# A change to a kernel

A Trainium2 kernel in raw Bass. Each change is traced through the code before it is run; then its result is given, and at the end why.

## The inputs

From the reference program:

~~~python
D_MODEL = 1024
BATCH = 1
SEQ = 512
DEPTH = 2
GRID_W = 64
CTX_LEN = 256
N_MIXERS = 2
N_GLA_LAYERS = (DEPTH + 1) // 2
N_MLA_LAYERS = DEPTH // 2
EPS = 1e-6
GLA_HEADS = 4
GLA_DK = D_MODEL // 2 // GLA_HEADS
GLA_DV = D_MODEL // GLA_HEADS
GLA_GATE_RANK = 16
GLA_GATE_NORMALIZER = 16.0
GLA_CHUNK = 64
GLA_IN = 2 * GLA_HEADS * GLA_DK + 2 * GLA_HEADS * GLA_DV
MLA_HEADS = 8
MLA_NOPE = 128
MLA_ROPE = 64
MLA_QK = MLA_NOPE + MLA_ROPE
MLA_V = 128
MLA_Q_RANK = 384
MLA_KV_RANK = 256
MLA_DOWN = MLA_Q_RANK + MLA_KV_RANK + MLA_ROPE
ROPE_THETA = 10000.0
ROPE_FREQS = MLA_ROPE // 4
Q_BLOCK = 128
D_FF = 2816
CONV_W = 3
CHUNK = 64
HEAD_DIM = 64
H_A = 8
LEFT_CHUNKS = 8
REL_MAX = 256
H_B = 4
H_C = 8
H_IDX = 4
D_IDX = 64
TOPK_MAX = 256
H_X = 4
MEM_LEN = 256
D_FF_2 = -(-8 * D_MODEL // (3 * 256)) * 256
QB = 128
W_A = H_A * HEAD_DIM
W_B = H_B * 2 * HEAD_DIM
W_C = H_C * HEAD_DIM
N_IN = 3 * W_A + 3 * W_B + 3 * W_C + H_IDX * D_IDX + D_IDX + H_IDX + 3 * D_MODEL
def setup_inputs(seed=0):
    out = dict(first_inputs(seed))
    for name, value in second_inputs(seed + 1).items():
        if name != "x":
            out[name + "_2"] = value
    return out
def setup_inputs(seed=0):
    import zlib
    import numpy as np
    out = dict(_drawn_inputs(seed))
    spreads = {}
    factors = {'gla_gate_b': 3.245,
     'gla_out_norm': 3.416,
     'mla_q_lora_norm': 8.0,
     'mla_kv_lora_norm': 3.79,
     'mla_q_norm': 8.0,
     'mla_k_norm': 8.0,
     'ffn_conv_b': 3.058,
     'norm_cross_2': 6.989,
     'mem_norm_2': 4.821}
    for name, (base, spread) in spreads.items():
        noise = np.random.default_rng([zlib.crc32(name.encode()), seed]).standard_normal(out[name].shape)
        drawn = base * np.exp(spread * noise) if base else spread * noise
        out[name] = __import__('jax').numpy.asarray(drawn.astype(out[name].dtype))
    for name, factor in factors.items():
        out[name] = (out[name] * factor).astype(out[name].dtype)
    return out
~~~

## The kernel

This version passes the check below. Parts that the changes do not touch are left out, as marked.

~~~python
import math
from contextlib import ExitStack
import numpy as np
import concourse.bass as bass
from concourse import mybir
F32 = mybir.dt.float32
F32R = mybir.dt.float32r
ALU = mybir.AluOpType
ACT = mybir.ActivationFunctionType
AXX = mybir.AxisListType.X
P = 128
D = 1024
DT = D // P
CTX, SEQ = 256, 512
TOK = CTX + SEQ
BANK = 512
# ... lines 17 to 19 left out
ALL = [(0, CTX), (CTX, SEQ)]
MAIN = [(CTX, SEQ)]
FF = 2816
FT = FF // P
# ... lines 24 to 30 left out
SLOTS = 4
SPLITS = 2
STAGE = 14756
GROUP = 3
# ... lines 35 to 77 left out
        self.at = {}
        self.bank = {}
        self.chunk = {}
def build(nc, io, counts):
    known = counts.known
    ctx = ExitStack()
    with ctx:
        def sb(name, shape):
            return ctx.enter_context(nc.sbuf_tensor(name, shape, F32))
        X = sb("X", [P, DT, TOK])
        ring = sb("ring", [P, SLOTS, SLOT])
        vec = sb("vec", [P, NVEC])
# ... lines 90 to 95 stand in the diff
        spare = sb("spare", [P, 2, BANK])
        ada_rows = spare
        under = sb("under", [P, 2 * SPLITS * SLOT])
# ... lines 99 to 140 left out
        pe_done = ctx.enter_context(nc.semaphore("pe_done"))
        act_done = ctx.enter_context(nc.semaphore("act_done"))
        dve_done = ctx.enter_context(nc.semaphore("dve_done"))
        slot_loaded = [ctx.enter_context(nc.semaphore(f"slot_loaded_{i}")) for i in range(SLOTS)]
# ... lines 145 to 149 left out
        def mark(e, *keys):
            counts.n[e] = counts.n.get(e, 0) + 1
            for k in keys:
                counts.at.setdefault(k, {})[e] = counts.n[e]
            return 1
        def at(key, e=None):
            if known is None:
                return 1
            if e is None:
                (n,) = known.at[key].values()
                return n
            return known.at[key].get(e, 0)
# ... lines 162 to 164 left out
            eng.wait_ge(act_done, at(("end", name), "act"))
            eng.wait_ge(dve_done, at(("end", name), "dve"))
# ... lines 167 to 172 stand in the diff
        def pieces(key, w, a, b, split=False, width=256):
            for i, c0 in enumerate(range(a, b, width)):
                piece((key, i), [(0, cols(w, c0, min(c0 + width, b)))], split)
        def weights_list():
            def ada(l, c):
                pieces(("ada", l, c), io["w_ada"][l], 512 * c, 512 * c + 512)
# ... lines 179 to 181 left out
            for h in range(GLA_H):
                piece((("gla_in", h), 0), [(0, cols(g_in, h * 128, h * 128 + 128)),
                                           (128, cols(g_in, 512 + h * 128, 640 + h * 128))])
                piece((("gla_in", h), 1), [(0, cols(g_in, 1024 + h * 256, 1280 + h * 256))])
                ada(0, 4 + 2 * h)
                ada(0, 5 + 2 * h)
# ... lines 188 to 213 stand in the diff
            piece(("mla_down", 2), [(0, cols(dn, 512, pe0 + ROPE)), (192, cols(dn, pe0, pe0 + ROPE))], True)
            for g in range(4):
                piece(("mla_uq", g), [(0, cols(io["mla_w_uq"][0], 384 * g, 384 * g + 384))])
# ... lines 217 to 223 stand in the diff
                piece(("idx", l, 1), [(0, cols(w, 4864, 4928)), (64, cols(w, 4864, 4932))], True)
                for b in (0, 2, 1):
# ... lines 226 to 228 left out
                for b, c in GATE_ORDER:
                    u = ("w_up_a_2", "w_up_b_2", "w_up_c_2")[b]
                    for i in range(2):
                        g0 = 4608 + 324 + 1024 * b + 512 * c + 256 * i
                        piece((("gate", l, b, c), i), [(0, cols(w, g0, g0 + 256))], True)
                        if i == 0:
                            piece(("mixup", l, b, c), [(0, cols(io[u][l], 512 * c, 512 * c + 512))])
                pieces(("mixout", l), io["w_out_2"][l], 0, D)
# ... lines 237 to 244 stand in the diff
        for i, (key, parts, split) in enumerate(plan):
            loads[i % SLOTS] += 16 * len(parts)
            where[key] = (i, loads[i % SLOTS])
# ... lines 248 to 258 left out
        def raw_slot(key):
            kt, width = piece_shape(key)
            return ring[:, where[key][0] % SLOTS, 0:kt * width]
        def weights(key):
            i, n = where[key]
            nc.tensor.wait_ge(slot_loaded[i % SLOTS], n)
# ... lines 265 to 268 left out
        def split_act(k):
# ... lines 270 to 275 left out
            nc.scalar.wait_ge(slot_loaded[i % SLOTS], n)
            nc.scalar.copy(split_slot(key, WH), raw_slot(key)).then_inc(act_done, mark("act", ("rounded", k)))
        def split_dve(k):
# ... lines 279 to 282 left out
            nc.vector.tensor_tensor(split_slot(key, WL), raw_slot(key), split_slot(key, WH).bitcast(F32),
                                    ALU.subtract).then_inc(dve_done, mark("dve", ("split", k), used(key)))
# ... lines 285 to 290 left out
        def used(key):
            return ("slot_used", where[key][0])
        bank_user = [None] * 8
        turn = [0]
        def take(key, bank=None):
            if bank is None:
                bank = turn[0] % 6
                turn[0] += 1
            counts.bank[key] = bank
            if bank_user[bank] is not None:
                if by_act := at(("free", bank_user[bank]), "act"):
                    nc.tensor.wait_ge(act_done, by_act)
                if by_dve := at(("free", bank_user[bank]), "dve"):
                    nc.tensor.wait_ge(dve_done, by_dve)
            bank_user[bank] = key
            return ps[:, bank, :]
# ... lines 307 to 386 left out
            return late_tiles if spec[0] == "n0f" else (NF, NR)
# ... lines 388 to 398 left out
        def square_act(spec, i):
            key, groups, gains, shifts = spec
            n, t0, tn = residual_tiles(spec)[i]
# ... lines 402 to 409 stand in the diff
            key, groups, gains, shifts = spec
# ... lines 411 to 416 left out
            m.then_inc(pe_done, mark("pe", ("hsq_read", key, i), ("hms", key, t0)))
        def hr_act(spec, t0, tn):
            key = spec[0]
            r = norm_buffers(spec)[1][:, t0:t0 + tn]
            nc.scalar.wait_ge(pe_done, at(("hms", key, t0)))
            nc.scalar.activation(r, bank_of(("hms", key, t0))[:, 0:tn], ACT.Ln, bias=eps[:, :]).then_inc(
# ... lines 423 to 425 left out
        def hnorm_act(spec, between=lambda i: None):
# ... lines 427 to 437 left out
        def hnorm_dve(spec, between=lambda i: None):
# ... lines 439 to 453 left out
            for i, (k, t0, tn) in enumerate(tiles):
# ... lines 455 to 461 left out
                nc.vector.scalar_tensor_tensor(norm_buffers(spec)[0][:, i % 3, 0:tn], X[:, k, t0:t0 + tn], gains(k, 0 if t0 else 1),
                                               norm_buffers(spec)[1][:, t0:t0 + tn], ALU.mult, ALU.mult).then_inc(
# ... lines 464 to 483 left out
        def hs(k, t0, tn, main=False):
# ... lines 485 to 489 left out
        def ada_pe(l, c, bank=None):
            out = take(("ada", l, c), bank)
            for i in range(2):
                w = weights((("ada", l, c), i))
                for k in range(DT):
                    j = 32 * (k % 4)
                    m = nc.tensor.matmul(out[j:j + 32, 256 * i:256 * i + 256], cond[:, k, :], w[:, k, :],
                                         start=(k < 4), stop=(k >= DT - 4))
                m.then_inc(pe_done, mark("pe", ("ada", l, c), used((("ada", l, c), i))))
        def ada_turn_pe(l, c, bank=None):
            nc.tensor.wait_ge(act_done, at(("ada_rows", l, c)))
            out = take(("ada_turned", l, c), bank)
            for j in range(4):
                m = nc.tensor.matmul(out[:, 2 * j:2 * j + 2], ada_rows[:, c % 2, 128 * j:128 * j + 128], sel[:, :],
                                     start=True, stop=True)
            m.then_inc(pe_done, mark("pe", ("ada_turned", l, c)))
        def ada_act(l, c):
            nc.scalar.wait_ge(pe_done, at(("ada", l, c)))
            if c >= 2:
# ... lines 509 to 514 stand in the diff
                m = nc.vector.tensor_tensor(
                    modv[:, l, 4 * c:4 * c + 4, s],
                    bank_of(("ada_turned", l, c))[:, 0:8].rearrange("p (j s) -> p j s", s=2)[:, :, s],
                    v("b_ada", 48 * l + 4 * c, 4), ALU.add)
                m.then_inc(dve_done, mark("dve", ("mod", l, c), ("free", ("ada_turned", l, c))))
        def gains_dve(l, which):
            for c in range(2 + 6 * which, 4 + 6 * which):
                nc.vector.wait_ge(dve_done, at(("mod", l, c)))
            for s in range(2):
                nc.vector.scalar_tensor_tensor(
                    gain[:, l, which, s, :], modv[:, l, 8 + 24 * which:16 + 24 * which, s], 1.0,
                    v(("norm_mix", "norm_ffn")[which], 8 * l, 8), ALU.add, ALU.mult).then_inc(dve_done, mark("dve", ("gain", l, which)))
        def residual_pe(key, act_in, groups, spec, chunks=None, passes=None):
            done = 0
            for name, tokens in passes or [(key, groups)]:
                for ck, n0, nn in chunks or [((name, i), 2 * i, 2) for i in range(DT // 2)]:
                    w = weights(ck)
                    kt = w.shape[1]
                    for j in range(nn):
                        for t0, tn in tokens:
                            out = take((key, "out", n0 + j, t0))[:, 0:tn]
                            m = mms(out, [(w[:, k, 128 * j:128 * j + 128], act_in(k, t0, tn)) for k in range(kt)])
                            m.then_inc(pe_done, mark("pe", (key, "out", n0 + j, t0), used(ck)))
# ... lines 538 to 543 left out
        def residual_act(spec, split=None, before=4):
# ... lines 545 to 557 left out
        def residual_dve(key, groups, g, spec, split=None, before=4):
# ... lines 559 to 580 left out
        def start_pool():
            nc.gpsimd.dma_start(vec[:, :], io["vec"]).then_inc(consts_loaded, 16)
            nc.gpsimd.dma_start(mats[:, :, :], io["mats"]).then_inc(consts_loaded, 16)
            nc.gpsimd.dma_start(X[:, :, :], io["xT"]).then_inc(x_loaded, 16)
            w1 = gla_buf()["w1"]
            w2 = gla_buf()["w2"]
            for d in range(2):
                nc.gpsimd.dma_start(w1[:, d], io["gla_gate_w1"][0, d].rearrange("(t p) r -> p t r", p=P)
                                    ).then_inc(stage_loaded, 16)
                nc.gpsimd.dma_start(w2[0:16, d], io["gla_gate_w2"][0, d]).then_inc(stage_loaded, 16)
# ... lines 591 to 601 left out
        def start_act():
            nc.scalar.wait_ge(consts_loaded, 32)
            nc.scalar.wait_ge(dve_done, at(("cond0",)))
            for s, name in enumerate(("c", "c_ctx")):
                nc.scalar.activation(cond[:, :, s], v(name, 0, 8), ACT.Silu).then_inc(act_done, mark("act", ("cond",)))
            for c in range(4):
                ada_act(0, c)
        def start_pe():
            nc.tensor.wait_ge(consts_loaded, 32)
            nc.tensor.wait_ge(act_done, at(("cond",)))
            nc.tensor.wait_ge(dve_done, at(("sel", 3)))
            for c in range(4):
                ada_pe(0, c)
                if c:
                    ada_turn_pe(0, c - 1)
# ... lines 617 to 622 stand in the diff
            for j in range(1, 4):
                nc.vector.wait_ge(dve_done, at(("sel", j - 1)))
                nc.vector.tensor_tensor(sel[:, :], sel[:, :], mat("ident")[:, 32 * j:32 * j + 2], ALU.add).then_inc(
# ... lines 626 to 684 left out
        def proj_pe(h, what, i):
            p = h % 2
            if what in ("q", "k"):
# ... lines 688 to 692 left out
                m.then_inc(pe_done, mark("pe", (what, h, t0), used((("gla_in", h), 0))))
# ... lines 694 to 699 left out
            elif what == "v":
# ... lines 701 to 703 left out
                m.then_inc(pe_done, mark("pe", ("v", h, i), used((("gla_in", h), 1))))
# ... lines 705 to 774 left out
        def proj_dve(h, what, i):
            p = h % 2
            E = gb["E", i] if what != "ada" else None
            if what == "min":
                if h >= 2:
                    nc.vector.wait_ge(pe_done, at(("o", h - 2, 5)))
                for t0, tn in ALL:
                    nc.vector.wait_ge(act_done, at(("abs", h, i)))
                    nc.vector.tensor_scalar(gb["KI", i, p][:, t0:t0 + tn], bank_of(("g", h, i, t0))[:, 0:tn],
                                            v("gate_b", 4 * i + h), 0.0, ALU.add, ALU.min).then_inc(
                                                dve_done, mark("dve", ("minz", h, i), ("free", ("g", h, i, t0))))
            elif what == "B":
# ... lines 787 to 792 left out
                nc.vector.tensor_tensor_scan(o, gb["reset"], g, 0.0, ALU.mult, ALU.add).then_inc(dve_done, mark("dve", ("B", h, i)))
            elif what == "QD":
                nc.vector.wait_ge(act_done, at(("E1", h, i)))
                nc.vector.wait_ge(act_done, at(("qs", h)))
                nc.vector.tensor_tensor(gb["QD", i, p], gb["Q"], E, ALU.mult).then_inc(dve_done, mark("dve", ("QD0", h, i)))
                nc.vector.tensor_copy(gb["EL", i, p], chunks(E)[:, :, LAST[i]]).then_inc(dve_done, mark("dve", ("QD", h, i)))
            elif what == "KI":
                B = gb["B", i, p]
                nc.vector.wait_ge(act_done, at(("E2", h, i)))
                nc.vector.wait_ge(act_done, at(("ks", h)))
                nc.vector.tensor_tensor(gb["KI", i, p], gb["K"], E, ALU.mult).then_inc(dve_done, mark("dve", ("KI", h, i)))
# ... lines 804 to 806 left out
            elif what == "KS":
                nc.vector.wait_ge(act_done, at(("E3", h, i)))
                nc.vector.tensor_tensor(E, gb["K"], E, ALU.mult).then_inc(dve_done, mark("dve", ("KS", h, i)))
# ... lines 810 to 854 left out
        def mask_gla_dve(h, s):
            for d in range(2):
# ... lines 857 to 861 left out
                nc.vector.tensor_tensor(gb["A", d][:, s % 2, :], bank_of(("a", h, s))[:, 128 * d:128 * d + 128],
                                        mat(("mask_fwd", "mask_bwd")[d]), ALU.mult).then_inc(
                                            dve_done, mark("dve", ("A", h, s, d), ("free", ("a", h, s))))
        def state_gla_dve(h, s):
# ... lines 866 to 871 left out
            for i in range(2):
                for d in range(2):
# ... lines 874 to 876 left out
                    if n < 11:
# ... lines 878 to 883 left out
                        nc.vector.scalar_tensor_tensor(
                            gb["S", d][:, (n + 1) % 3, :], gb["S", d][:, n % 3, :], gb["EL", d, p][:, c:c + 1],
                            bank_of(("kv", h, s, c % 2))[:, 256 * d:256 * d + 256], ALU.mult, ALU.add).then_inc(
                                dve_done, mark("dve", ("S", h, n + 1, d), ("free", ("kv", h, s, c % 2))))
        def output_gla_dve(h, s):
            for d in range(2):
# ... lines 890 to 895 left out
                else:
                    nc.vector.wait_ge(dve_done, at(("O0", h, t)))
                    nc.vector.tensor_tensor(o, out, o, ALU.add).then_inc(
# ... lines 899 to 919 left out
        def gla_r_pe(n, i):
# ... lines 921 to 924 left out
            m.then_inc(pe_done, mark("pe", ("r", n, t0), used(("gla_r", n // 2))))
# ... lines 926 to 933 left out
        def gla_y_dve(n, i):
# ... lines 935 to 938 left out
            nc.vector.tensor_tensor(y, y, gb["O"][:, n, t0:t0 + tn], ALU.mult).then_inc(dve_done, mark("dve", ("y",)))
# ... lines 940 to 989 left out
        def gla_dve():
# ... lines 991 to 1008 left out
                gla_y_dve(n, i)
# ... lines 1010 to 1019 stand in the diff
                    for t0, tn in reversed(groups):
                        tiles = [(take(("up", tag, j, part, t0))[:, 0:tn], lambda k, part=part: two(w, k, 128 * part, 128 * part + 128), t0, tn)
                                 for part in range(2)]
                        first_mms3(spec, tiles).then_inc(pe_done, mark("pe", ("up", tag, j, 0, t0), ("up", tag, j, 1, t0),
                                                                       split_used(("up", tag, j))))
                for part in range(2) if j else ():
                    for t0, tn in groups:
                        out = take(("up", tag, j, part, t0))[:, 0:tn]
# ... lines 1028 to 1035 stand in the diff
                return [(tiles[k][0] // 4, [(n % 4, t0, tn) for n, t0, tn in tiles[k:k + 4]]) for k in range(0, 16, 4)]
            return [(i, [(n, t0, tn) for n in range(4) for t0, tn in groups]) for i in range(2)]
        def down_pe(tag, groups, g, spec):
            done = 0
            for j in group(g):
                nc.tensor.wait_ge(dve_done, at(("inter", tag, j)))
            for i, tiles in down_order(groups, g, spec):
                w = split_weights((("down", tag, g), i))
                for n, t0, tn in tiles:
                    out = take(("down", tag, g, 4 * i + n, t0))[:, 0:tn]
                    m = mms3(out, [(two(w, k, 128 * n, 128 * n + 128),
                                    (IH[:, g % 2, k, t0:t0 + tn], IL[:, g % 2, k, t0:t0 + tn]))
                                   for k in range(len(group(g)))])
# ... lines 1049 to 1063 stand in the diff
            g, k = j // GROUP, j % GROUP
            if g >= 2:
                nc.scalar.wait_ge(pe_done, at(("down", tag, g - 2)))
# ... lines 1067 to 1069 left out
        def rest_inter_dve(tag, j, t0):
            g, k = j // GROUP, j % GROUP
            nc.vector.wait_ge(act_done, at(("inter_rounded", tag, j)))
# ... lines 1073 to 1079 stand in the diff
                    nc.scalar.wait_ge(dve_done, at(("inter", tag, j - 2)))
                for part in range(2):
                    t = 22 * part + j
                    for t0, tn in groups if j else reversed(groups):
                        key = ("up", tag, j, part, t0)
                        nc.scalar.wait_ge(pe_done, at(key))
                        nc.scalar.activation(
                            conv[:, j % 2, part, t0:t0 + tn], bank_of(key)[:, 0:tn], ACT.Identity,
                            scale=v("conv_w", 132 * l + 44 + t), bias=v("conv_b", 44 * l + t)).then_inc(
                                act_done, mark("act", ("mid", tag, j, part, t0), ("free", key)))
                h = conv[:, j % 2, 1, groups[0][0]:TOK]
# ... lines 1091 to 1099 stand in the diff
                    t = 22 * part + j
                    for t0, tn in groups if j else reversed(groups):
                        key = ("up", tag, j, part, t0)
                        u = bank_of(key)
                        cv = conv[:, j % 2, part, :]
                        nc.vector.wait_ge(act_done, at(("mid", tag, j, part, t0)))
                        nc.vector.scalar_tensor_tensor(
                            cv[:, t0 + 1:t0 + tn], u[:, 0:tn - 1], v("conv_w", 132 * l + t), cv[:, t0 + 1:t0 + tn],
                            ALU.mult, ALU.add).then_inc(dve_done, mark("dve", ("left", tag, j, part, t0)))
                        nc.vector.wait_ge(dve_done, at(("left", tag, j, part, t0)))
# ... lines 1110 to 1115 stand in the diff
                a = conv[:, j % 2, 0, t0:TOK]
# ... lines 1117 to 1124 stand in the diff
                key = ("up", tag, j, 0, CTX)
                nc.scalar.wait_ge(pe_done, at(key))
# ... lines 1127 to 1131 left out
        def swiglu_dve(tag, g):
            for j in group(g):
# ... lines 1134 to 1137 left out
                nc.vector.tensor_tensor(conv[:, j % 2, 0, CTX:TOK], bank_of(key), conv[:, j % 2, 1, CTX:TOK],
                                        ALU.mult).then_inc(dve_done, mark("dve", ("hidden", tag, j), ("free", key)))
# ... lines 1140 to 1159 left out
        def down_dve(tag, groups, g, gate, spec):
            for i in range(2):
                split_dve(after((("down", tag, g), i)))
# ... lines 1163 to 1168 stand in the diff
                square_act(spec, i)
            split_act(after((("down", tag, g), 1)))
# ... lines 1171 to 1179 left out
        def last_down_dve(tag, g, gate, spec):
            tiles = residual_tiles(spec)
            split_dve(after((("down", tag, g), 0)))
            for n, t0, tn in tiles[:8]:
                down_tile_add_dve(tag, g, n, t0, tn, gate, spec)
            split_dve(after((("down", tag, g), 1)))
            for n, t0, tn in tiles[8:12]:
                down_tile_add_dve(tag, g, n, t0, tn, gate, spec)
            gains_dve(1, 0)
            gains_dve(1, 1)
            def between(i):
                if i < 4:
                    down_tile_add_dve(tag, g, *tiles[12 + i], gate, spec)
# ... lines 1193 to 1210 stand in the diff
                    down_dve(tag, groups, g - 1, gate, spec)
        def swiglu_ffn_act(tag, spec):
            for g in range(GROUPS + 1):
# ... lines 1214 to 1223 left out
        def attention(name, items, scale, P_, PT, small, combine=None, P1=None, banks=None):
# ... lines 1225 to 1276 left out
            def smax_dve(i):
                it = items[i]
                for c in range(len(it["prods"])):
# ... lines 1280 to 1284 left out
                    elif it["mask"] is not None:
# ... lines 1286 to 1291 left out
                        nc.vector.tensor_tensor(S, s, bias, ALU.add).then_inc(dve_done, mark("dve", (name, "biased", i), *[("free", k) for k in skeys(i, c)], *([("bias_free", name[1], it["head"])] if name[2] == 0 else [])))
# ... lines 1293 to 1299 left out
                    nc.vector.tensor_scalar(sm(i, c, 1), sm(i, c, 0), -scale, None, ALU.mult).then_inc(dve_done, mark("dve", (name, "nmax", i, c)))
            def norm_dve_(i):
# ... lines 1302 to 1306 left out
                if len(it["prods"]) == 2:
                    p1 = P1[:, i % 2, 0:it["keys"]]
                    nc.vector.wait_ge(dve_done, at((name, "r", i, 1)))
                    nc.vector.tensor_scalar(p1, p1, sm(i, 1, 3), combine, ALU.mult, ALU.mult).then_inc(dve_done, mark("dve", (name, "p1", i)))
                    nc.vector.wait_ge(dve_done, at((name, "p1", i)))
                    nc.vector.scalar_tensor_tensor(p, p, sm(i, 0, 3), p1, ALU.mult, ALU.add).then_inc(dve_done, mark("dve", (name, "p", i)))
                else:
                    nc.vector.wait_ge(dve_done, at((name, "r", i, 0)))
                    nc.vector.tensor_scalar(p, p, sm(i, 0, 3), None, ALU.mult).then_inc(dve_done, mark("dve", (name, "p", i)))
# ... lines 1316 to 1497 left out
        def latent_norms():
            items, slots, rows = {}, [], []
            def add(key, tiles, mean, gains):
# ... lines 1501 to 1543 left out
            first_mms3(hnorms["n1"], tiles).then_inc(pe_done, mark("pe", (("dq", 0), CTX), (("dq", 1), CTX),
                                                                   split_used(("mla_down", 0))))
# ... lines 1546 to 1834 left out
        MQ = [mq_(128 * qt + 128) for qt in range(4)]
# ... lines 1836 to 1839 left out
        IT, WK = spare[:, 0, :], spare[:, 1, :]
# ... lines 1841 to 1891 left out
        def index_score_dve(l, qt):
            n = 128 * qt + 128
            acc, tmp = MQ[qt], IT[:, 0:n]
# ... lines 1895 to 2138 left out
        def lambda_dve(l):
            need_load(nc.vector, ("block2", l))
            for i in range(2):
                nc.vector.tensor_tensor(LV[:, 2 * i, :], LV[:, 2 * i, :], LV[:, 2 * i + 1, :], ALU.mult).then_inc(dve_done, mark("dve", ("lm", l, i)))
                nc.vector.wait_ge(dve_done, at(("lm", l, i)))
                nc.vector.tensor_reduce(LAM[:, i:i + 1], LV[:, 2 * i, :], AXX, ALU.add).then_inc(dve_done, mark("dve", ("ls", l)))
# ... lines 2145 to 2147 left out
            nc.vector.tensor_scalar(LAM[:, 4:5], LAM[:, 5:6], -lam_init(l), None, ALU.add).then_inc(dve_done, mark("dve", ("lam", l)))
# ... lines 2149 to 2162 left out
        def gate_pe(part):
            _, l, b, c, j, s = part
            key = part[:5]
            gate = (("gate", l, b, c), j // 2)
            if s == 0:
                take(key, FILL[0])
            if s < 4:
# ... lines 2170 to 2173 left out
                if s == 3:
                    m.then_inc(pe_done, mark("pe", key, split_used(gate)))
# ... lines 2176 to 2182 left out
            m.then_inc(pe_done, mark("pe", ("mu",) + key[1:], used(("mixup", l, b, c))))
# ... lines 2184 to 2200 left out
        def gate_dve(part):
# ... lines 2202 to 2205 left out
            if s == 4:
# ... lines 2207 to 2216 left out
                nc.vector.tensor_tensor(dst, ps[:, FILL[1], :], GSB[:, i % 2, :], ALU.mult).then_inc(
                    dve_done, mark("dve", ("free", ("mu", l, b, c, j)), ("gated", l, i)))
                if b:
                    nc.vector.wait_ge(dve_done, at(("gated", l, i)))
                    nc.vector.tensor_tensor(y, y, dst, ALU.add).then_inc(dve_done, mark("dve", ("summed", l, i)))
# ... lines 2222 to 2255 left out
        def cross_pe(l):
            w = weights((("xkv", l), 0))
            for j in range(2):
                out = take(("xk", l, j))[:, 0:CTX]
                m = mms(out, [(w[:, k, 128 * j:128 * j + 128], X[:, k, 0:CTX]) for k in range(DT)])
                m.then_inc(pe_done, mark("pe", ("xk", l, j), used((("xkv", l), 0))))
            w = weights((("xkv", l), 1))
            for t in range(2):
                out = take(("xv", l, t))[:, 0:CTX]
                m = mms(out, [(X[:, k, 128 * t:128 * t + 128], w[:, k, :]) for k in range(DT)])
                m.then_inc(pe_done, mark("pe", ("xv", l, t), used((("xkv", l), 1))))
            w = split_weights(("xq", l))
            tiles = [(take(("xq", l, j)), lambda k, j=j: two(w, k, 128 * j, 128 * j + 128), CTX, SEQ) for j in range(2)]
            first_mms3(hnorms["x", l], tiles).then_inc(pe_done, mark("pe", ("xq", l, 0), ("xq", l, 1), split_used(("xq", l))))
# ... lines 2270 to 2304 left out
        def mod_gate(l, which):
            return lambda n, c: modv[:, l, 16 + 24 * which + n, c:c + 1]
# ... lines 2307 to 2313 left out
        def final_dve():
            nc.vector.wait_ge(act_done, at(("hr", "final", CTX)))
            for k in range(DT):
                nc.vector.scalar_tensor_tensor(FIN[:, k, :], X[:, k, CTX:TOK], v("final_norm", k), NR[:, CTX:TOK],
                                               ALU.mult, ALU.mult).then_inc(dve_done, mark("dve", ("fin", k // 2)))
# ... lines 2319 to 2323 left out
        hnorms = {"n0f": adaln("n0f", ALL, 0, 1), "n1": adaln("n1", ALL, 1, 0), "n1f": adaln("n1f", MAIN, 1, 1),
                  "final": ("final", MAIN, None, None)}
        for l in range(2):
            for key, name in (("m", "norm_mix_2"), ("x", "norm_cross"), ("f", "norm_ffn_2")):
                hnorms[key, l] = ((key, l), MAIN, lambda k, c, name=name, l=l: v(name, 8 * l + k), None)
            norms["subln", l] = subln_items(l)
        def subln_gain_dve(l):
# ... lines 2331 to 2361 stand in the diff
                width = parts[-1][0] + parts[-1][1].shape[2]
                kt = parts[0][1].shape[1]
                slot = ring[:, i % SLOTS, 0:kt * width].rearrange("p (t n) -> p t n", n=width)
                for c0, src in parts:
                    sp.dma_start(slot[:, :, c0:c0 + src.shape[2]], src).then_inc(slot_loaded[i % SLOTS], 16)
            for i in range(4):
                sp.wait_ge(dve_done, at(("fin", i)))
                sp.dma_start(io["outT"][:, 2 * i:2 * i + 2], FIN[:, 2 * i:2 * i + 2, :]).then_inc(out_stored, 16)
            sp.wait_ge(out_stored, 64)
        @block.tensor
        def _(pe):
# ... lines 2373 to 2376 left out
            gla_z_pe()
            meet("pe", pe, "gla_z")
# ... lines 2379 to 2390 stand in the diff
                second_pe(l)
                meet("pe", pe, ("second", l))
# ... lines 2393 to 2399 left out
                cross_pe(l)
                meet("pe", pe, ("cross", l))
# ... lines 2402 to 2408 stand in the diff
            ln_exp_tables()
            meet("act", act, "start")
# ... lines 2411 to 2413 left out
            gla_z_act()
            meet("act", act, "gla_z")
# ... lines 2416 to 2429 stand in the diff
                first_act(l)
                meet("act", act, ("first", l))
# ... lines 2432 to 2451 left out
        def _(dve):
# ... lines 2453 to 2459 left out
            gla_dve()
# ... lines 2461 to 2474 stand in the diff
                meet("dve", dve, ("first", l))
# ... lines 2476 to 2494 left out
        def _(pool):
            start_pool()
            pool.wait_ge(dve_done, at(("hnormed", "n1")))
# ... lines 2498 to 2507 left out
def kernel(**inputs):
# ... lines 2509 to 2530 left out
    at = np.clip(384 + np.arange(P)[:, None] - np.arange(SEQ)[None], -63, 256) + 63
    arrays["relb"] = np.ascontiguousarray(a["rel_bias_a_2"][:, :, at])
    def make(counts):
        nc = bacc.Bacc("TRN2", target_bir_lowering=False, num_devices=1)
        io = {n: nc.dram_tensor(f"in_{n}", x.shape, F32, kind="ExternalInput").ap() for n, x in arrays.items()}
        io["outT"] = nc.dram_tensor("out_0", (P, DT, SEQ), F32, kind="ExternalOutput").ap()
# ... lines 2537 to 2544 left out
~~~

## The check

Each version is built for the chip and then run in the instruction-level simulator with its race detector on. The run must end, and the outputs must be finite and agree with the reference within bounds. A version can fail by a data race, a semaphore race, a deadlock, NaN or inf, wrong values, a read of memory that it has not written, or a refusal by the build. The simulator fills memory that was never written with NaN and refuses most reads of bytes that still belong to an earlier tile.

## Change 1, to the kernel above

~~~diff
--- before.py
+++ after.py
@@ -90,6 +90,7 @@
         mats = sb("mats", [P, len(MATS), P])
         cond = sb("cond", [P, DT, 32])
         sel = sb("sel", [P, 2])
+        ones = sb("ones", [P, 1])
         modv = sb("modv", [P, 2, 48, 2])
         gain = sb("gain", [P, 2, 2, 2, DT])
         eps = sb("eps", [P, 1])
@@ -167,6 +168,11 @@
         def cols(w, a, b):
             return w.rearrange("(t p) n -> p t n", p=P)[:, :, a:b]
         plan = []
+        GROUPS = -(-FT // GROUP)
+        ADA_UP = {0: 0, 1: 1, 2: 3, 3: 5, 4: 7, 5: 9, 6: 11}
+        ADA_DOWN = {g: 2 * g + 2 for g in range(5)}
+        def group(g):
+            return range(GROUP * g, min(GROUP * g + GROUP, FT))
         GATE_ORDER = [(0, 0), (2, 0), (1, 0), (0, 1), (2, 1), (1, 1)]
         def piece(key, parts, split=False):
             plan.append((key, parts, split))
@@ -188,26 +194,27 @@
             pieces("gla_r", g_in, 2048, 3072)
             pieces(("gla_out", CTX), io["gla_w_out"][0], 0, D)
             pieces(("gla_out", 0), io["gla_w_out"][0], 0, D)
-            def ffn(tag, up, down, extra):
+            def ada_rows_of(c, i):
+                piece((("ada", 1, c), i), [(0, cols(io["w_ada"][1][512 * i:512 * i + 512, :], 512 * c, 512 * c + 512))])
+            def ffn(tag, up, down):
                 def ups(g):
-                    for j in range(GROUP * g, min(GROUP * g + GROUP, FT)):
+                    for j in group(g):
                         piece(("up", tag, j), [(0, cols(up, 128 * j, 128 * j + 128)),
                                                (128, cols(up, FF + 128 * j, FF + 128 * j + 128))], True)
-                        if j % 2:
-                            extra(j // 2)
+                        if tag == "a0" and g in ADA_UP and j % GROUP < 2:
+                            ada_rows_of(ADA_UP[g], j % GROUP)
                 def downs(g):
                     rows = down[128 * GROUP * g:128 * min(GROUP * g + GROUP, FT), :]
-                    pieces(("down", tag, g), rows, 0, D, True, 512)
+                    for i in range(2):
+                        piece((("down", tag, g), i), [(0, cols(rows, 512 * i, 512 * i + 512))], True)
+                        if tag == "a0" and g in ADA_DOWN:
+                            ada_rows_of(ADA_DOWN[g], i)
                 for g in range(-(-FT // GROUP)):
                     ups(g)
                     if g:
                         downs(g - 1)
                 downs(FT // GROUP)
-            def ada1(c):
-                ada(1, c)
-                if c == FT // 2 - 1:
-                    ada(1, c + 1)
-            ffn("a0", io["ffn_w_up"][0], io["ffn_w_down"][0], ada1)
+            ffn("a0", io["ffn_w_up"][0], io["ffn_w_down"][0])
             dn = io["mla_w_down"][0]
             pieces("mla_down", dn, 0, 512, True)
             pe0 = Q_RANK + KV_RANK
@@ -217,7 +224,7 @@
                 piece(("mla_ukv", g), [(0, cols(io["mla_w_ukv"][0], 512 * g, 512 * g + 512))])
             pieces("mla_out", io["mla_w_out"][0][0:768, :], 0, D)
             piece("mla_out_2", [(0, cols(io["mla_w_out"][0][768:1024, :], 0, D))])
-            ffn("a1", io["ffn_w_up"][1], io["ffn_w_down"][1], lambda c: None)
+            ffn("a1", io["ffn_w_up"][1], io["ffn_w_down"][1])
             for l in range(2):
                 w = io["w_in_2"][l]
                 piece(("idx", l, 0), [(0, cols(w, 4608, 4864))], True)
@@ -237,8 +244,9 @@
                 pieces(("xkv", l), io["w_kv_x_2"][l], 0, 512)
                 piece(("xq", l), [(0, cols(io["w_q_x_2"][l], 0, 256))], True)
                 piece(("xo", l), [(0, cols(io["w_o_x_2"][l], 0, 1024))])
-                ffn(f"b{l}", io["w_gu_2"][l], io["w_down_2"][l], lambda c: None)
+                ffn(f"b{l}", io["w_gu_2"][l], io["w_down_2"][l])
         weights_list()
+        summed_pieces = [(("ada", 1, c), i) for c in range(12) for i in range(2)]
         where = {}
         loads = [0] * SLOTS
         splits = []
@@ -402,8 +410,8 @@
             nc.scalar.wait_ge(dve_done, at(("res", key, n, t0)))
             if i >= 2:
                 nc.scalar.wait_ge(pe_done, at(("hsq_read", key, i - 2)))
-            elif ("ada_turned", 1, 10 + i) in counts.at and key == "n1":
-                nc.scalar.wait_ge(pe_done, at(("ada_turned", 1, 10 + i)))
+            elif key == "n1":
+                nc.scalar.wait_ge(pe_done, at(("ada_turned", 1, 11)))
             nc.scalar.activation(NSQ[:, i % 2, 0:tn], X[:, n, t0:t0 + tn], ACT.Square).then_inc(
                 act_done, mark("act", ("hsq", key, i)))
         def mean_pe(spec, i):
@@ -509,6 +517,37 @@
                 nc.scalar.wait_ge(pe_done, at(("ada_turned", l, c - 2)))
             nc.scalar.copy(ada_rows[:, c % 2, :], bank_of(("ada", l, c))).then_inc(
                 act_done, mark("act", ("ada_rows", l, c), ("free", ("ada", l, c))))
+        ada_sums = spare
+        def ada_part_dve(c, ks):
+            if ks[0] == 0:
+                if c == 0:
+                    for t0 in (0, CTX):
+                        nc.vector.wait_ge(pe_done, at(("hms", "n0f", t0)))
+                else:
+                    nc.vector.wait_ge(pe_done, at(("ada_turned", 1, c - 1)))
+                    ada_dve(1, c - 1)
+            for k in ks:
+                key = (("ada", 1, c), k // 4)
+                n, loads_n = where[key]
+                nc.vector.wait_ge(slot_loaded[n % SLOTS], loads_n)
+                x = raw_slot(key).rearrange("p (t n) -> p t n", n=512)[:, k % 4, :]
+                for s in range(2):
+                    acc = ada_sums[:, s, :]
+                    if k == 0:
+                        m = nc.vector.tensor_scalar(acc, x, cond[:, k, s:s + 1], None, ALU.mult)
+                    else:
+                        nc.vector.wait_ge(dve_done, at(("ada_part", c, k - 1, s)))
+                        m = nc.vector.scalar_tensor_tensor(acc, x, cond[:, k, s:s + 1], acc, ALU.mult, ALU.add)
+                    m.then_inc(dve_done, mark("dve", ("ada_part", c, k, s), *([used(key)] if k % 4 == 3 else []),
+                                              *([("ada_sum", c)] if k == DT - 1 else [])))
+        def ada_sum_pe(c):
+            nc.tensor.wait_ge(dve_done, at(("ada_sum", c)))
+            out = take(("ada_turned", 1, c))
+            for j in range(4):
+                for s in range(2):
+                    m = nc.tensor.matmul(out[:, 2 * j + s:2 * j + s + 1], ada_sums[:, s, 128 * j:128 * j + 128], ones[:, :],
+                                         start=True, stop=True)
+            m.then_inc(pe_done, mark("pe", ("ada_turned", 1, c)))
         def ada_dve(l, c):
             nc.vector.wait_ge(pe_done, at(("ada_turned", l, c)))
             for s in range(2):
@@ -617,6 +656,7 @@
             ada_turn_pe(0, 3)
         def start_dve():
             nc.vector.memset(eps[:, :], EPS).then_inc(dve_done, mark("dve", ("eps",)))
+            nc.vector.memset(ones[:, :], 1.0).then_inc(dve_done, mark("dve", ("ones",)))
             nc.vector.memset(cond[:, :, :], 0.0).then_inc(dve_done, mark("dve", ("cond0",)))
             nc.vector.wait_ge(consts_loaded, 32)
             nc.vector.tensor_copy(sel[:, :], mat("ident")[:, 0:2]).then_inc(dve_done, mark("dve", ("sel", 0)))
@@ -1010,10 +1050,9 @@
             norm_dve(ALL_NORMS[6:])
             for n, i in R_TILES[12:]:
                 gla_y_dve(n, i)
-        GROUPS = -(-FT // GROUP)
-        def group(g):
-            return range(GROUP * g, min(GROUP * g + GROUP, FT))
-        def up_pe(tag, groups, g, extra, spec):
+        ADA_BEFORE_UP = {0: 0, 1: 2, 2: 4, 3: 6, 4: 8, 5: 10}
+        ADA_BEFORE_DOWN = {0: 1, 1: 3, 2: 5, 3: 7, 4: 9, 5: 11}
+        def up_pe(tag, groups, g, spec):
             for j in group(g):
                 w = split_weights(("up", tag, j))
                 if j == 0:
@@ -1028,8 +1067,8 @@
                         m = mms3(out, [(two(w, k, 128 * part, 128 * part + 128), hs(k, t0, tn, groups is MAIN))
                                        for k in range(DT)])
                         m.then_inc(pe_done, mark("pe", ("up", tag, j, part, t0), split_used(("up", tag, j))))
-                if j % 2:
-                    extra(j // 2)
+                if tag == "a0" and j % GROUP == 0 and j and g - 1 in ADA_BEFORE_UP:
+                    ada_sum_pe(ADA_BEFORE_UP[g - 1])
         def down_order(groups, g, spec):
             if spec[0] == "n1" and g == GROUPS - 1:
                 tiles = residual_tiles(spec)
@@ -1049,15 +1088,17 @@
                     m.then_inc(pe_done, mark("pe", ("down", tag, g, 4 * i + n, t0), ("down", tag, g),
                                              split_used((("down", tag, g), i))))
                     done += 1
+                    if tag == "a0" and done == 4 and g in ADA_BEFORE_DOWN:
+                        ada_sum_pe(ADA_BEFORE_DOWN[g])
                     if g == GROUPS - 1 and done > MEAN_LAG:
                         mean_pe(spec, done - 1 - MEAN_LAG)
             if g == GROUPS - 1:
                 for i in range(done - MEAN_LAG, done):
                     mean_pe(spec, i)
-        def ffn_pe(tag, groups, extra, spec, out_spec):
+        def ffn_pe(tag, groups, spec, out_spec):
             for g in range(GROUPS + 1):
                 if g < GROUPS:
-                    up_pe(tag, groups, g, extra, spec)
+                    up_pe(tag, groups, g, spec)
                 if g:
                     down_pe(tag, groups, g - 1, out_spec)
         def round_inter_act(tag, j, t0):
@@ -1073,7 +1114,7 @@
             nc.vector.tensor_tensor(IL[:, g % 2, k, t0:TOK], conv[:, j % 2, 0, t0:TOK],
                                     IH[:, g % 2, k, t0:TOK].bitcast(F32), ALU.subtract).then_inc(
                                         dve_done, mark("dve", ("inter", tag, j)))
-        def conv_act(tag, l, groups, g, extra):
+        def conv_act(tag, l, groups, g):
             for j in group(g):
                 split_act(after(("up", tag, j)))
                 if j >= 2:
@@ -1091,9 +1132,7 @@
                 nc.scalar.wait_ge(dve_done, at(("conv", tag, j, 1)))
                 nc.scalar.activation(h, h, ACT.Silu).then_inc(act_done, mark("act", ("silu", tag, j)))
                 round_inter_act(tag, j, groups[0][0])
-                if j % 2:
-                    extra(j // 2)
-        def conv_dve(tag, l, groups, g, extra):
+        def conv_dve(tag, l, groups, g):
             for j in group(g):
                 split_dve(after(("up", tag, j)))
                 for part in range(2):
@@ -1110,6 +1149,8 @@
                         nc.vector.scalar_tensor_tensor(
                             cv[:, t0:t0 + tn - 1], u[:, 1:tn], v("conv_w", 132 * l + 88 + t), cv[:, t0:t0 + tn - 1],
                             ALU.mult, ALU.add).then_inc(dve_done, mark("dve", ("conv", tag, j, part), ("free", key)))
+                if tag == "a0" and g in ADA_UP:
+                    ada_part_dve(ADA_UP[g], ((0, 1, 2), (3, 4, 5), (6, 7))[j % GROUP])
                 nc.vector.wait_ge(act_done, at(("silu", tag, j)))
                 nc.vector.wait_ge(dve_done, at(("conv", tag, j, 0)))
                 t0 = groups[0][0]
@@ -1117,8 +1158,6 @@
                 nc.vector.tensor_tensor(a, a, conv[:, j % 2, 1, t0:TOK], ALU.mult).then_inc(
                     dve_done, mark("dve", ("hidden", tag, j)))
                 rest_inter_dve(tag, j, t0)
-                if j % 2:
-                    extra(j // 2)
         def swiglu_act(tag, g):
             for j in group(g):
                 split_act(after(("up", tag, j)))
@@ -1163,6 +1202,10 @@
                 for n in range(4 * i, 4 * i + 4):
                     for t0, tn in groups:
                         down_tile_add_dve(tag, g, n, t0, tn, gate, spec)
+                    if tag == "a0" and g in ADA_DOWN:
+                        ada_part_dve(ADA_DOWN[g], (n,))
+                    elif tag == "a0" and g == 5 and n == 1:
+                        ada_dve(1, 11)
         def last_down_act(tag, g, spec):
             split_act(after((("down", tag, g), 0)))
             for i in range(8):
@@ -1193,18 +1236,18 @@
                 elif i == 7:
                     split_dve(after(("mla_down", 0)))
             hnorm_dve(spec, between)
-        def conv_ffn_act(tag, l, groups, extra, spec):
+        def conv_ffn_act(tag, l, groups, spec):
             for g in range(GROUPS + 1):
                 if g < GROUPS:
-                    conv_act(tag, l, groups, g, extra)
+                    conv_act(tag, l, groups, g)
                 if g == GROUPS and spec[0] == "n1":
                     last_down_act(tag, g - 1, spec)
                 elif g:
                     down_act(tag, groups, g - 1, spec)
-        def conv_ffn_dve(tag, l, groups, gate, extra, spec):
+        def conv_ffn_dve(tag, l, groups, gate, spec):
             for g in range(GROUPS + 1):
                 if g < GROUPS:
-                    conv_dve(tag, l, groups, g, extra)
+                    conv_dve(tag, l, groups, g)
                 if g == GROUPS and spec[0] == "n1":
                     last_down_dve(tag, g - 1, gate, spec)
                 elif g:
@@ -2331,31 +2374,11 @@
             nc.vector.tensor_scalar(LAM[:, 6:7], v("subln", l), 1.0 - lam_init(l), None, ALU.mult).then_inc(
                 dve_done, mark("dve", ("sg", l)))
             nc.vector.wait_ge(dve_done, at(("sg", l)))
-        def ada1_pe(c):
-            ada_pe(1, c)
-            if c:
-                ada_turn_pe(1, c - 1)
-            if c == FT // 2 - 1:
-                ada_pe(1, c + 1)
-                ada_turn_pe(1, c)
-                ada_turn_pe(1, c + 1)
-        def ada1_act(c):
-            ada_act(1, c)
-            if c == FT // 2 - 1:
-                ada_act(1, c + 1)
-        def ada1_dve(c):
-            if c:
-                ada_dve(1, c - 1)
-            if c == FT // 2 - 1:
-                ada_dve(1, c)
-                ada_dve(1, c + 1)
-        def nothing(c):
-            pass
         block = ctx.enter_context(nc.Block())
         @block.sync
         def _(sp):
             for i, (key, parts, split) in enumerate(plan):
-                if i >= SLOTS and plan[i - SLOTS][2]:
+                if i >= SLOTS and (plan[i - SLOTS][2] or plan[i - SLOTS][0] in summed_pieces):
                     sp.wait_ge(dve_done, at(("slot_used", i - SLOTS)))
                 elif i >= SLOTS:
                     sp.wait_ge(pe_done, at(("slot_used", i - SLOTS)))
@@ -2379,12 +2402,12 @@
             gla_pe()
             meet("pe", pe, "gla_norm")
             residual_pe("gla_out", lambda k, t0, tn: Y[:, k, t0:t0 + tn], ALL, hnorms["n0f"], passes=GLA_OUT)
-            ffn_pe("a0", ALL, ada1_pe, hnorms["n0f"], hnorms["n1"])
+            ffn_pe("a0", ALL, hnorms["n0f"], hnorms["n1"])
             latent_pe()
             nc.tensor.wait_ge(act_done, at(("mO", 15)))
             residual_pe("mla_out", lambda k, t0, tn: MO[:, 6 + k, :], MAIN, hnorms["n1f"], [("mla_out_2", 0, 8)])
             norm_pe(norms["mem"], 6)
-            ffn_pe("a1", MAIN, nothing, hnorms["n1f"], hnorms["m", 0])
+            ffn_pe("a1", MAIN, hnorms["n1f"], hnorms["m", 0])
             for l in range(2):
                 first_pe(l)
                 meet("pe", pe, ("first", l))
@@ -2402,7 +2425,7 @@
                 cross_steps_pe(l)
                 meet("pe", pe, ("crossatt", l))
                 residual_pe(("xo", l), lambda k, t0, tn: XO[:, k, :], MAIN, hnorms["f", l], [(("xo", l), 0, 8)])
-                ffn_pe(f"b{l}", MAIN, nothing, hnorms["f", l], hnorms["final"] if l else hnorms["m", 1])
+                ffn_pe(f"b{l}", MAIN, hnorms["f", l], hnorms["final"] if l else hnorms["m", 1])
         @block.scalar
         def _(act):
             start_act()
@@ -2416,14 +2439,14 @@
             gla_act()
             meet("act", act, "gla_norm")
             gla_out_act(hnorms["n0f"])
-            conv_ffn_act("a0", 0, ALL, ada1_act, hnorms["n1"])
+            conv_ffn_act("a0", 0, ALL, hnorms["n1"])
             latent_act()
             need_load(act, "axial")
             mem_squares_act()
             residual_act(hnorms["n1f"], split_at["up", "a1", 0])
             hnorm_act(hnorms["n1f"])
             rstd_act(norms["mem"], 0)
-            conv_ffn_act("a1", 1, MAIN, nothing, hnorms["m", 0])
+            conv_ffn_act("a1", 1, MAIN, hnorms["m", 0])
             ln_exp_tables()
             for l in range(2):
                 hnorm_act(hnorms["m", l])
@@ -2461,14 +2484,14 @@
             meet("dve", dve, "gla_norm")
             gains_dve(0, 1)
             gla_out_dve(mod_gate(0, 0), hnorms["n0f"])
-            conv_ffn_dve("a0", 0, ALL, mod_gate(0, 1), ada1_dve, hnorms["n1"])
+            conv_ffn_dve("a0", 0, ALL, mod_gate(0, 1), hnorms["n1"])
             latent_dve()
             nc.vector.wait_ge(dve_done, at(("half_added",)))
             residual_dve("mla_out", MAIN, mod_gate(1, 0), hnorms["n1f"], split_at["up", "a1", 0])
             hnorm_dve(hnorms["n1f"])
             need_load(dve, "axial")
             norm_dve(norms["mem"])
-            conv_ffn_dve("a1", 1, MAIN, mod_gate(1, 1), nothing, hnorms["m", 0])
+            conv_ffn_dve("a1", 1, MAIN, mod_gate(1, 1), hnorms["m", 0])
             for l in range(2):
                 hnorm_dve(hnorms["m", l])
                 first_dve(l)
~~~

### Trace

1. Inventory, in diff order.
- New SBUF tensor `ones` [P,1].
- `GROUPS` and `group` move up; tables `ADA_UP` and `ADA_DOWN` appear.
- Layer-1 ada pieces become `ada_rows_of(c, i)`: 512 rows by 512 columns, interleaved in "a0" ups and downs. `extra` is gone.
- `summed_pieces` lists the 24 of them.
- `square_act`: for "n1", squares 0 and 1 wait for `("ada_turned", 1, 11)`.
- `ada_part_dve` accumulates in `ada_sums = spare`; `ada_sum_pe` reduces over partitions with `ones`.
- `start_dve` memsets `ones`.
- `up_pe`, `down_pe`, `conv_dve` and `down_dve` call the new parts; the `ada1_*` functions go; sync waits on `dve_done` for summed pieces.

2. Arithmetic. Part k computes acc += w[128k+p, n]·cond[p,k,s]. Piece i holds rows 512i onward, split `(t p)`, so `key = k // 4` and `k % 4` select rows 128k..128k+127. `ada_sum_pe` computes `ada_sums[:, s, 128j:128j+128].T @ ones` into column 2j+s. `ada_dve` reads columns 0:8 as `(j s)`. The old path selected columns 0 and 1 of cond's last axis, the same s. Each output is one matmul with start and stop, so a later start clearing bits in that bank drops no partial sum. Values match.

3. Shape and legality. A piece is 4·512 = 2048 elements per partition, equal to the 8·256 of an up piece. `rearrange("p (t n)", n=512)` gives t=4. The sync block gets kt=4, width=512. `piece_shape` is in left-out lines; it already serves kt=3 and kt=2. The fp32 [P,1] scalars `cond[:, k, s:s+1]` are legal DVE operands. All operands start at partition 0, so both SBUF inputs share a quadrant. The matmul has 128 stationary columns, one moving column, fp32 in PSUM. `ones` adds 4 bytes per partition before padding; the total cannot be formed because sizes are left out.

4. Is `ones` written first? Its memset precedes every `ada_sum` mark on DVE, and PE waits `at(("ada_sum", c))`. Cond is written by ACT; does DVE have an order with it? At c=0 DVE waits for both `("hms", "n0f", t0)`, PE work after PE's wait `at(("cond",))`. That chain covers cond.

5. Same-engine chains. The Trainium skill's VectorE page says DRAIN does not make a read-after-write safe. For k>0 the code has `wait_ge(dve_done, at(("ada_part", c, k - 1, s)))`. For k=0 acc is only written, after `ada_turned(c-1)`; PE had waited for the preceding sum. In-place `scalar_tensor_tensor` reads and writes the same element positions.

6. Spare aliasing. At c=0 both n0f mean matmuls are complete, and the first write also follows conv j=0, whose inputs come from up j=0. If NSQ lies in spare, n1's first two squares wait for turn 11, the last read. Later squares follow those on ACT and wait for `hsq_read`. The old `ada_rows` for layer 1 is gone; layer 0's turns are earlier on PE than those hms matmuls. This closes.

7. Pairing of tables (FT=22, GROUPS=8). DVE: g=0 c=0; g=1 c=1, then down 0 c=2; g=2 c=3, down 1 c=4; ...; g=5 c=9, down 4 c=10; g=6 c=11. PE: sum 0 after up 3; sum 1 in down 0; sum 2 after up 6; ...; sum 9 in down 4; sum 10 after up 18; sum 11 in down 5. Each sum c follows its DVE parts in program phase. `ada_dve(1, c-1)` runs at the start of part c, and `ada_dve(1, 11)` once at g=5, n=1.

8. Deadlock by ring? Number from up0=0: ada(0,0)=1, up1=2, ada(0,1)=3, up2=4, up3=5, ada(1,0)=6, up4=7, ada(1,1)=8, up5=9, down(0,0)=10, ada(2,0)=11, down(0,1)=12, ada(2,1)=13, up6=14, ada(3,0)=15, up7=16, ada(3,1)=17, up8=18.
- Load 5 waits use of 1, marked at k=3 in conv j=1. ACT and DVE need up3 at j=2: fine, since the j=1 part stands before DVE's wait for silu.
- Load 7 waits use of 3, k=7 in j=2; needed at j=3.
- Load 10 waits use of 6, k=3 in j=4; needed at j=5.
- Load 12 waits use of 8, j=5; needed in down 0.
- Load 15 waits use of 11, n=3; load 17 waits use of 13, n=7; up8 is needed at j=7.
Middle and late groups repeat with the same spacing. At g=6, ada(11,0) follows up18 and ada(11,1) follows up19. Downs 5 to 7 carry no ada pieces, so only earlier uses gate them.

9. Deadlock by PSUM bank? Six banks rotate. In down 0, PE issues four tiles, then takes bank T1; six takes back is an up5 output, freed by conv j=5. DVE adds tiles 0 and 1, then waits for T1. PE reaches T1 with no further help from DVE. Tile 5 then reuses tile 0's bank, already freed. After up3's four takes comes T0; the next use of its bank is the second take of up5, while `ada_dve(1,0)` frees it in conv j=3. At up6, T2's bank was used six takes back by a down tile, already added by DVE. In down 5, T11 is issued after four tiles and DVE waits for it only after adding four. All progress.

10. Were later bank positions shifted? The old path took 12+12=24 banks in a0, the new one 12; both are 0 mod 6, so the following rotation begins where it did.

11. Semaphores. `at(("slot_used", n))` unpacks one engine. Summed pieces are marked only by DVE with `used(key)` at k%4==3; the second mark, s=1, prevails. Sync waits `dve_done` for those. The slot's next load cannot increment `slot_loaded` before that, so DVE's wait value has one source. Split pieces keep their path.

12. Removed waits. The old PE wait for `ada_rows` and ACT's wait for `ada(1,c)` protected buffers now unused in layer 1. `gains_dve(1, *)` still waits `mod`, and all of c=0..11 are marked by down 5, before `last_down_dve`.

13. Weighing. No fault follows from the printed lines. The riskiest access is `ada_sums` rewritten at k=0 while PE may still read it; `wait_ge(pe_done, at(("ada_turned", 1, c - 1)))` closes it. What remains open is left-out space sizes and helpers. The forecast is that the version should pass.

Verdict before the run: it passes the check (chance of passing: 88 in 100).

### Result

The version passed the check. It also gave the right result on a Trainium2 chip.

## Why change 1 passed

A near version deadlocked:

~~~text
DeadlockException: Deadlock detected!
simulate(): machine quiescent with 40 timeline(s) still parked — deadlock:
  core 0 I-21800: parked on SemWait { wait: SyncWait { sync_type: semaphore, id: 100, ant_name: Some("pe_done"), wait_mode: sem_ge_imm, wait_value: Some(568), wait_reg: None }, receive_overhead_ns: 4 }
  core 0 I-27892: parked on SemWait { wait: SyncWait { sync_type: semaphore, id: 100, ant_name: Some("pe_done"), wait_mode: sem_ge_imm, wait_value: Some(562), wait_reg: None }, receive_overhead_ns: 11 }
[cut]
~~~

From that version to this one:

~~~diff
--- before.py
+++ after.py
@@ -1205,4 +1205,6 @@
                     if tag == "a0" and g in ADA_DOWN:
                         ada_part_dve(ADA_DOWN[g], (n,))
+                    elif tag == "a0" and g == 5 and n == 1:
+                        ada_dve(1, 11)
         def last_down_act(tag, g, spec):
             split_act(after((("down", tag, g), 0)))
@@ -1227,5 +1229,4 @@
             for n, t0, tn in tiles[8:12]:
                 down_tile_add_dve(tag, g, n, t0, tn, gate, spec)
-            ada_dve(1, 11)
             gains_dve(1, 0)
             gains_dve(1, 1)
~~~

The easiest place to break is the PSUM bank of `("ada_turned", 1, 11)`. In `down_pe` for g=5, `if tag == "a0" and done == 4` calls `ada_sum_pe(11)`, whose `take` claims one of six rotating banks (`turn[0] % 6`). Tiles 4 to 8, counted from 0, take the next five banks. Tile 9 gets the same bank again, and `take` makes PE wait on `dve_done` for the `("free", ...)` mark that only `ada_dve(1, 11)` sets.

Here `elif tag == "a0" and g == 5 and n == 1:` runs `ada_dve(1, 11)` once DVE has added tiles 0 to 3. It waits for a turn that PE issues directly after tile 3, without needing any later DVE work, so the bank is freed before PE needs it for tile 9.

The near version ran `ada_dve(1, 11)` only in `last_down_dve`, after twelve tiles of g=7. DVE then needs tile 9 of g=5 first, and PE cannot issue it until DVE frees the bank: a cycle. The message fits: the two printed waits are on `pe_done`, for 568 and 562. It names neither engine; one is likely DVE's wait for that tile, and the other a wait downstream of the stopped PE. PE's own wait is not in the printed part. The rule comes from the code, in `take`.

The trace in hindsight. Step 9 decided the case: it placed turn 11 after four tiles of down 5 and noted that DVE waits for it "only after adding four". With step 7's `ada_dve(1, 11)` at g=5, n=1, that covers the risk. Step 9 does not name the next user of that bank, tile 9, so "All progress" is asserted for down 5 rather than counted. The pass settles for this program the doubts left in step 13, space sizes and helpers. Step 6's NSQ aliasing and step 3's `piece_shape` rested on left-out lines.

To carry over. When a change adds a `take` from a rotating set of PSUM banks, count to the take that gets the same bank again, and check that the freeing instruction stands on its engine before any wait for that later take's result.
